# A change to a kernel

A Trainium2 kernel in raw Bass. Each change is traced through the code before it is run; then its result is given, and at the end why.

## The inputs

From the reference program:

~~~python
D_MODEL = 2048
BATCH = 1
SEQ = 256
DEPTH = 1
DEC_BATCH = 8
DEC_SEQ = 4
PAST_LEN = 2048
PAGE_SIZE = 128
HG_HEADS = 16
HG_DK = 128
HG_DV = 128
HG_CHUNK = 32
GDN_QK_HEADS = 16
GDN_V_HEADS = 32
GDN_DK = 128
GDN_DV = 128
GDN_CHUNK = 64
CONV_W = 4
D_FF = 4 * D_MODEL
NORM_EPS = 1e-6
HG_W = HG_HEADS * HG_DK
HG_VW = HG_HEADS * HG_DV
GDN_QK_W = GDN_QK_HEADS * GDN_DK
GDN_V_W = GDN_V_HEADS * GDN_DV
CONV_CH = 2 * GDN_QK_W + GDN_V_W
GDN_SCALE = GDN_DK ** -0.5
IN_SPLITS = (HG_W, HG_W, HG_VW, HG_VW, GDN_QK_W, GDN_QK_W, GDN_V_W, GDN_V_W, GDN_V_HEADS, GDN_V_HEADS, D_MODEL, D_MODEL)
N_IN = 4 * HG_W + 2 * GDN_QK_W + 2 * GDN_V_W + 2 * GDN_V_HEADS + 2 * D_MODEL
kernel_name = "hybrid_hgrn2_gdn_decoder_step"
_drawn_inputs = setup_inputs
def setup_inputs(seed: int = 0) -> dict:
    key = jax.random.key(seed)
    ks = jax.random.split(key, 24)
    f32 = jnp.float32
    def nrm(k, shape, scale):
        return jax.random.normal(k, shape, f32) * scale
    dt = jnp.exp(jax.random.uniform(ks[14], (DEPTH, GDN_V_HEADS), f32, math.log(1e-3), math.log(1e-1)))
    return {
        "x_prompt": nrm(ks[0], (BATCH, SEQ, D_MODEL), 1.0),
        "x_sample": nrm(ks[1], (DEC_BATCH, DEC_SEQ, D_MODEL), 1.0),
        "state_hgrn": nrm(ks[2], (DEPTH, DEC_BATCH, HG_HEADS, HG_DK, HG_DV), 0.5),
        "state_gdn": nrm(ks[3], (DEPTH, DEC_BATCH, GDN_V_HEADS, GDN_DK, GDN_DV), 0.1),
        "cache_conv": nrm(ks[4], (DEPTH, DEC_BATCH, CONV_W - 1, CONV_CH), 1.0),
        "c_prompt": nrm(ks[5], (BATCH, D_MODEL), 1.0),
        "c_sample": nrm(ks[6], (DEC_BATCH, D_MODEL), 1.0),
        "lb_logits": nrm(ks[7], (DEPTH + 1, HG_W), 0.1),
        "w_ada": nrm(ks[8], (DEPTH, D_MODEL, 6 * D_MODEL), 0.5 * D_MODEL ** -0.5),
        "b_ada": nrm(ks[9], (DEPTH, 6 * D_MODEL), 0.02),
        "norm_g": 1.0 + nrm(ks[10], (DEPTH, 4, D_MODEL), 0.02),
        "w_in": nrm(ks[11], (DEPTH, D_MODEL, N_IN), D_MODEL ** -0.5),
        "conv_w": nrm(ks[12], (DEPTH, CONV_W, CONV_CH), CONV_W ** -0.5),
        "A_log": jnp.log(jax.random.uniform(ks[13], (DEPTH, GDN_V_HEADS), f32, 1.0, 16.0)),
        "dt_bias": dt + jnp.log(-jnp.expm1(-dt)),
        "hg_norm_g": 1.0 + nrm(ks[15], (DEPTH, HG_DV), 0.02),
        "gdn_norm_g": 1.0 + nrm(ks[16], (DEPTH, GDN_DV), 0.02),
        "w_out_hg": nrm(ks[17], (DEPTH, HG_VW, D_MODEL), HG_VW ** -0.5),
        "w_out_gdn": nrm(ks[18], (DEPTH, GDN_V_W, D_MODEL), GDN_V_W ** -0.5),
        "w_o": nrm(ks[19], (DEPTH, D_MODEL, D_MODEL), D_MODEL ** -0.5),
        "w_up": nrm(ks[20], (DEPTH, D_MODEL, D_FF), D_MODEL ** -0.5),
        "w_down": nrm(ks[21], (DEPTH, D_FF, D_MODEL), D_FF ** -0.5),
    }
def setup_inputs(seed=0):
    import zlib
    import numpy as np
    out = dict(_drawn_inputs(seed))
    spreads = {}
    factors = {}
    for name, (base, spread) in spreads.items():
        noise = np.random.default_rng([zlib.crc32(name.encode()), seed]).standard_normal(out[name].shape)
        drawn = base * np.exp(spread * noise) if base else spread * noise
        out[name] = jnp.asarray(drawn.astype(out[name].dtype))
    for name, factor in factors.items():
        out[name] = (out[name] * factor).astype(out[name].dtype)
    return out
~~~

## The kernel

This version passes the check below. Parts that the changes do not touch are left out, as marked.

~~~python
from contextlib import ExitStack
import concourse.bass as bass
from concourse import mybir
F32 = mybir.dt.float32
F32R = mybir.dt.float32r
ALU = mybir.AluOpType
ACT = mybir.ActivationFunctionType
TABLE_SET = "natural_log_exp_and_others"
P = 128
RAW = 8
SPLIT = 4
PK = 4
# ... lines 13 to 46 left out
class At:
# ... lines 48 to 51 left out
    def piece(self, k, q):
# ... lines 53 to 62 left out
    def slot(self, k, ring):
        return (self.piece0 + k) % ring
# ... lines 65 to 70 left out
def hybrid_layer(nc, x_prompt, x_sample, state_hgrn, state_gdn, cache_conv, c_prompt, c_sample, lb_logits,
# ... lines 72 to 74 left out
    TP, D = x_prompt.shape[1:]
    NB, TS = x_sample.shape[:2]
    NS = NB * TS
    T = TP + NS
    KT = D // P
    HH = state_hgrn.shape[2]
    GH = state_gdn.shape[2]
    GJ = GH // 2
    HC, GC = 32, 64
# ... lines 84 to 88 left out
    NC = 1 + NB
# ... lines 90 to 104 left out
    S_BG = 0
# ... lines 106 to 122 left out
    ADA_BLOCKS = 2 * D // AW
    MIXED = (S_WA, S_WB1, S_WB2, S_WO)
    MIXED_BLOCKS = KT // MIXED_SLABS
    def pos(slab, n=0, slabs=0, mixed=False):
        before = sum(16 * MIXED_BLOCKS for stage in MIXED if stage + KT <= slab)
        return At(slab, n, slabs, before, mixed)
    ADA_PARTS = 8 * ADA_BLOCKS
    ADA_LOADS = 16 * ADA_PARTS // (RAW // 2)
    with ExitStack() as ctx:
# ... lines 132 to 136 left out
        sg = {n: ctx.enter_context(nc.semaphore(n)) for n in SIGNALS}
        sg.update({later: sg[earlier] for later, earlier in COUNTS_ON.items()})
        assert EARLIER == HH == KT
        raw_in = [ctx.enter_context(nc.semaphore(f"raw_in{i}")) for i in range(RAW // 2)]
# ... lines 141 to 145 left out
        ahi = sb("ahi", [P, KT, T], F32R)
        alo = sb("alo", [P, KT, T], F32R)
        ohi = sb("ohi", [P, KT, T], F32R)
        olo = sb("olo", [P, KT, T], F32R)
        vec = sb("vec", [P, 4, P])
# ... lines 151 to 164 left out
        tab = sb("tab", [P, GH, 31])
        with ExitStack() as front:
# ... lines 167 to 177 left out
            with ExitStack() as part:
                sb = scoped(part)
                xtok = sb("xtok", [P, 2, D])
                xs = sb("xs", [P, D])
                mod1 = sb("mod1", [P, 2 * KT, NC])
# ... lines 183 to 190 left out
                atmp = sb("atmp", [P, 2, T])
# ... lines 192 to 277 left out
        R = {b: ctx.enter_context(nc.psum_tensor(f"bank{b}", [P, 512], F32)) for b in range(2, 8)}
        block = ctx.enter_context(nc.Block())
        def halves(ap):
            return ap[:, 0:TP], ap[:, TP:T].rearrange("p (b t) -> p b t", t=TS)
# ... lines 282 to 291 left out
        mod_rows = {S_WA: htok[0:2 * NC].rearrange("p a c -> p (a c)"), S_WB1: gA[0:2 * NC].rearrange("p a c -> p (a c)"),
                    S_WB2: ytok[0:2 * NC].rearrange("p k a c -> p (k a c)"), S_WO: ytok[0:2 * NC].rearrange("p k a c -> p (k a c)")}
# ... lines 294 to 299 left out
        ada_bias = vec[:, 1, :]
        taps = vec[:, 2:4, :].rearrange("p a (c b) -> p (a c) b", b=2 * GJ + GH)
        TAIL = UW - NB * (3 + TS)
        @block.sync
        def _(sp):
            def ada(c, l):
                column = (c // 2 + (c % 2) * (KT // 4)) * AW
                if 8 * c + l >= 4:
                    sp.wait_ge(sg["ada_used"], 8 * c + l - 3)
# ... lines 309 to 321 left out
                sp.dma_start(rows[:, 2 + a, :], conv_w[0, 2 * a:2 * a + 2, :].rearrange("c (k p) -> (c k) p", p=P)).then_inc(sg["rows_in"], 16)
            for a in range(2):
                sp.dma_start(xtok[:, a, :], x_prompt[0, a * P:(a + 1) * P, :]).then_inc(sg["x_in"], 16)
            sp.dma_start(xs[0:NS, :], x_sample.rearrange("b t d -> (b t) d")).then_inc(sg["x_in"], 16)
            for c in range(ADA_BLOCKS):
                for l in range(4 if c == 0 else 0, 8):
                    ada(c, l)
# ... lines 329 to 335 stand in the diff
                for h in range(2):
                    piece = at.piece(k, 2 * h)
                    pair_free(at, piece)
                    s = at.slot(piece, RAW)
                    k0 = row + 8 * h
                    sp.dma_start(raw[:, s:s + 2].rearrange("p a k c -> p (a k) c"),
                                 weights[:, bass.ds(k0, 8) if not isinstance(k0, int) else slice(k0, k0 + 8),
                                         bass.ds(col, P)]).then_inc(raw_in[s // 2], 16)
                    for i in at.ada_after(k, h)[::2]:
                        piece = at.ada_piece(k, h, i)
                        pair_free(at, piece)
                        s = at.slot(piece, RAW)
# ... lines 348 to 366 left out
            slab(pos(S_BG), 0, win, 0, GB)
# ... lines 368 to 391 left out
            for h in range(2):
                at = pos(S_END)
                sp.wait_ge(sg["lo_made"], at.pieces_before(2 * h) - 6)
                s = at.slot(2 * h, RAW)
# ... lines 396 to 413 left out
        def _(pe):
# ... lines 415 to 424 left out
            def ada_turn(c):
                pe.wait_ge(sg["ada_rows"], c + 1)
                if c > 1:
                    pe.wait_ge(sg["ada_free"], c - 1)
                for q in range(4):
                    last = turn(R[6 + c % 2][:, q * NC:(q + 1) * NC], modrow[:, c % 2, q * P:(q + 1) * P], ident[0:NC, 0:NC])
                last.then_inc(sg["ada_turned"], 1)
            def x_turn(group):
                pe.wait_ge(sg["x_scaled"], 1)
# ... lines 434 to 440 stand in the diff
                    turn(bank[:, TP:TP + P], xs[:, j * P:(j + 1) * P], ident[:, :]).then_inc(sg["x_turned"], 1)
            pe.wait_ge(sg["cs_made"], 1)
            for c in range(ADA_BLOCKS):
                if c > 1:
                    pe.wait_ge(sg["ada_rows"], c - 1)
                for l in range(8):
                    pe.wait_ge(raw_in[l % 4], 32 * c + 16 * (l // 4) + 16)
                    for a in range(2):
                        last = mm(acc[c % 2][0:NC, :], cst[:, 2 * l + a, :],
                                  raw[:, 2 * (l % 4) + a].rearrange("p k c -> p (k c)"), start=(l + a == 0), stop=(l == 7 and a == 1))
                    last.then_inc(sg["ada_used"], 1)
# ... lines 452 to 457 left out
            def products(at, k, hi, lo, between=None, ready=None, block=None):
                bank = acc[at.bank(k)]
                pe.wait_ge(sg[f"acc_free{at.bank(k)}"], at.drained(k))
                for q in range(4):
                    pe.wait_ge(sg["lo_made"], at.pieces_before(at.piece(k, q)) + 1)
                    if ready:
                        pe.wait_ge(sg[ready], PK * q + PK)
                    s = at.slot(at.piece(k, q), SPLIT)
# ... lines 466 to 480 left out
            def mod_product(at, piece, kt):
                pe.wait_ge(sg["lo_made"], at.pieces_before(piece) + 1)
                s = at.slot(piece, SPLIT)
                mm(R[4][0:2 * NC, :], cs2[:, kt, :], whi[:, s].rearrange("p k c -> p (k c)"), start=(kt == 0), stop=False)
                mm(R[4][0:2 * NC, :], cs2[:, kt, :], wlo[:, s].rearrange("p k c -> p (k c)"), start=False,
                   stop=(kt == KT - 1)).then_inc(sg["piece_used"], 1)
            def mod_turn(slab):
                for q in range(4):
                    last = turn(R[7][:, 2 * q * NC:2 * (q + 1) * NC], mod_rows[slab][:, q * P:(q + 1) * P], ident[0:2 * NC, 0:2 * NC])
# ... lines 490 to 495 left out
            def bg_steps(s):
                if s == 10:
                    pe.wait_ge(sg["bg_made"], 1)
                    for a in range(3):
                        rows_ = P if a < 2 else NS
                        last = turn(R[4][0:rows_, 64 * a:64 * a + 64], bg[:, 0, a * P:a * P + rows_], ident[0:64, 0:64])
# ... lines 502 to 512 left out
            def hgrn_steps(s, n):
                if s == 0:
# ... lines 515 to 525 left out
                    mm(R[4][0:NS, TP:T], hX[:, 1, TP:T], hX[:, 0, TP:T], start=True, stop=True).then_inc(sg["h_turned"], 1)
# ... lines 527 to 597 left out
            def delta_second(s, n, halos):
# ... lines 599 to 621 left out
                if s == 3:
# ... lines 623 to 630 left out
                    mm(R[5][0:NS, 160:192], gkT[:, TP:T], gqT[:, TP:T], start=True, stop=True).then_inc(sg["g_kk"], 1)
# ... lines 632 to 720 left out
                if s in WS:
# ... lines 722 to 725 left out
                    rows_ = slice(0, GC if c == 2 else P)
# ... lines 727 to 756 left out
            def delta_body(first):
                def body(at, n):
# ... lines 759 to 762 left out
                    for k in range(6):
                        products(at, k, ahi, alo, between)
# ... lines 765 to 771 left out
            for k in range(6):
                products(pos(S_GB0), k, ahi, alo, lambda s: delta_second(s, GJ - 1, GJ))
            loop(pe, plain(ahi, alo), S_GB1, 2, (KT - 6) // 2)
# ... lines 775 to 784 left out
            for j in range(KT):
# ... lines 786 to 788 left out
                turn(R[3 + j % 2][:, TP:T], xin[0:NS, 2, j * P:(j + 1) * P], ident[0:NS, 0:NS]).then_inc(sg["w_xturned"], 1)
            sum_channels(2)
            with pe.Fori(0, FG) as g:
                with pe.Fori(0, KT // 2) as n:
                    at = pos(S_FF, n + g * KT, 2)
                    for k in range(2):
                        products(at, k, ahi, alo, ready="b_lo")
# ... lines 796 to 801 left out
            def result_turn(n):
                for k in range(2):
# ... lines 804 to 807 left out
                    turn(R[3 + k][0:NS, 2 * P:3 * P], tu[:, k, TP:T], ident[:, :]).then_inc(sg["y_turned"], 1)
# ... lines 809 to 813 left out
        def _(act):
# ... lines 815 to 817 left out
            f(ce[:, 0, 0:KT], R[3][:, 0:KT], ACT.Exp, scale=-1.0)
            f(ce[:, 0, 16:16 + P], R[3][:, P:2 * P], ACT.Exp, scale=-1.0).then_inc(sg["c_exp"], 1)
            act.wait_ge(sg["lb_diff"], 1)
            f(lbx[:, 2:4, :], lbx[:, 0:2, :], ACT.Exp).then_inc(sg["lb_exp"], 1)
            def ada_out(c):
                act.wait_ge(sg["ada_used"], 8 * c + 8)
                if c > 1:
# ... lines 825 to 833 stand in the diff
            for a in range(2):
                f(xjunk[:, :], xtok[:, a, :], ACT.Square, accum_out=xss[:, 0, a:a + 1]).then_inc(sg["pro_act"], 1)
                act.wait_ge(sg["pro_act"], a + 1)
            f(xjunk[0:NS, :], xs[0:NS, :], ACT.Square, accum_out=xss[0:NS, 0, 2:3]).then_inc(sg["pro_act"], 1)
            act.wait_ge(sg["pro_act"], 3)
            f(xss[:, 1, :], xss[:, 0, :], ACT.Ln, scale=1.0 / D, bias=eps[:, :]).then_inc(sg["pro_act"], 1)
            act.wait_ge(sg["pro_act"], 4)
            f(xss[:, 2, :], xss[:, 1, :], ACT.Exp, scale=-0.5).then_inc(sg["x_rs"], 1)
            act.wait_ge(sg["cs_made"], 1)
            f(cs2[:, :, 0:NC], cst[:, :, :], ACT.Copy).then_inc(sg["c_exp"], 1)
            ada_out(1)
            for group in range(ADA_BLOCKS // 2 - 1):
                a_out(group)
                ada_out(2 * group + 2)
                ada_out(2 * group + 3)
            def split_hi(at, k):
                k += AHEAD
                s, r = at.slot(k, SPLIT), at.slot(k, RAW)
                act.wait_ge(raw_in[r // 2], ADA_LOADS + at.loads_done(k))
                act.wait_ge(sg["piece_used"], atleast0(at.pieces_before(k) - SPLIT + 1))
                f(whi[:, s], raw[:, r], ACT.Copy).then_inc(sg["hi_made"], 1)
            def slab_done(at, k):
                act.wait_ge(sg["piece_used"], at.slab_end(k))
            def mod_out(at, k, q):
                if at.mixed and (k, q) == (MIXED_SLABS - 1, 2):
                    act.wait_ge(sg["piece_used"], at.pieces_before(at.piece(k, q)))
                    f(mod_rows[at.slab0][:, 0:AW], R[4][0:2 * NC, :], ACT.Copy).then_inc(sg["ada_rows"], 1)
            def slab_hi(at, k):
                for q in range(4):
                    split_hi(at, at.piece(k, q))
                    mod_out(at, k, q)
                    if q % 2 == 1:
                        for i in at.ada_after(k, q // 2):
# ... lines 867 to 874 stand in the diff
                    f(bg[0:GH, 1, :], acc[0][0:GH, 0:T], ACT.Exp, scale=-1.0).then_inc(sg["beta_exp"], 1)
                if s == 3:
                    act.wait_ge(sg["acc_free0"], 1)
                    f(bg[GH:2 * GH, 2, :], bg[GH:2 * GH, 1, :], ACT.Abs).then_inc(sg["soft_exp"], 1)
                    act.wait_ge(sg["soft_exp"], 1)
                    f(bg[GH:2 * GH, 3, :], bg[GH:2 * GH, 2, :], ACT.Exp, scale=-1.0)
                    f(bgc[GH:2 * GH, 2:3], bgc[GH:2 * GH, 1:2], ACT.Exp).then_inc(sg["soft_exp"], 1)
# ... lines 882 to 889 left out
            def sigmoid(buf, out, exp_done, log_done, result):
                act.wait_ge(*exp_done)
                f(buf, buf, ACT.Ln, bias=ones[:, 0:1]).then_inc(log_done[0], 1)
                act.wait_ge(*log_done)
                f(out, buf, ACT.Exp, scale=-1.0).then_inc(result, 1)
            def hgrn_own(at, s, i):
                if s == 8:
                    slab_done(at, 0)
                    act.wait_ge(sg[f"acc_free{at.bank(1)}"], at.drained(1))
                    f(he[:, :], acc[at.bank(0)][:, 0:T], ACT.Exp, scale=-1.0).then_inc(sg["h_qexp"], 1)
                    sigmoid(he[:, :], he[:, :], (sg["h_qexp"], i + 1), (sg["h_qden"], i + 1), sg["h_qrec"])
                if s == 16:
                    slab_done(at, 1)
                    act.wait_ge(sg[f"acc_free{at.bank(0)}"], at.drained(0) + 1)
                    f(he[:, :], acc[at.bank(1)][:, 0:T], ACT.Exp,
                      scale=-1.0).then_inc(sg[f"acc_free{at.bank(1)}"], 1)
# ... lines 906 to 910 left out
                if s == 22:
# ... lines 912 to 916 left out
                    f(hE[:, 1, :], hD[:, 0, :], ACT.Exp, scale=-1.0)
                    f(hE[:, 2, :], hG[:, :], ACT.Exp)
                    f(hE[:, 3, :], hD[:, 1, :], ACT.Exp).then_inc(sg["h_e"], 1)
                if s == 24:
                    slab_done(at, 2)
                    act.wait_ge(sg["h_turned"], i)
                    f(hi_[:, :], acc[at.bank(2)][:, 0:T], ACT.Copy).then_inc(sg[f"acc_free{at.bank(2)}"], 1)
                if s == 32:
                    slab_done(at, 3)
                    act.wait_ge(sg["h_f"], i + 1)
                    f(he[:, :], acc[at.bank(3)][:, 0:T], ACT.Exp, scale=-1.0).then_inc(sg["h_gexp"], 1)
                    sigmoid(he[:, :], he[:, :], (sg["h_gexp"], i + 1), (sg["h_gden"], i + 1), sg["h_grec"])
            def hgrn_prev(s, n):
                if s == 1:
                    act.wait_ge(sg["h_turned"], n + 1)
                    act.wait_ge(sg["h_o"], n)
                    f(htok[:, :, :], R[2][:, :].rearrange("p (a d) -> p a d", d=P), ACT.Copy)
                    f(htoks[0:NS, :, :], R[3][0:NS, 0:2 * P].rearrange("p (k d) -> p k d", d=P), ACT.Copy).then_inc(sg["h_tok"], 1)
# ... lines 935 to 938 left out
                if s == 20:
                    act.wait_ge(sg["h_ss"], n + 1)
                    act.wait_ge(sg["h_t1"], n)
                    f(hse[:, :], R[4][:, 0:T], ACT.Ln, scale=1.0 / P, bias=eps[:, :]).then_inc(sg["h_ssln"], 1)
                    act.wait_ge(sg["h_ssln"], n + 1)
                    f(hrs[:, :], hse[:, :], ACT.Exp, scale=-0.5).then_inc(sg["h_rs"], 1)
                if s == 23:
                    act.wait_ge(sg["h_out"], n + 1)
                    f(ohi[:, n, :] if isinstance(n, int) else ohi[:, bass.ds(n, 1), :].squeeze(1), hof[:, :], ACT.Copy).then_inc(sg["h_ohi"], 1)
# ... lines 948 to 958 left out
            def gate(at, k, g, pairs):
                slab_done(at, k)
                act.wait_ge(sg["t_out"], atleast0(g - 1))
                f(pa[:, k % 2, :], acc[at.bank(k)][:, 0:T], ACT.Exp,
                  scale=-1.0).then_inc(sg[f"acc_free{at.bank(k)}"], 1)
# ... lines 964 to 983 left out
            def delta_own(at, s, j):
                if s in (8, 16, 24, 32):
# ... lines 986 to 990 left out
                    f(sample_of(gU[:, k, :], TS)[:, :, 3:], src[:, TP:T].rearrange("p (b t) -> p b t", t=TS),
                      ACT.Copy).then_inc(sg[f"acc_free{at.bank(k)}"], 1)
                if s in (12, 20, 28, 36):
# ... lines 994 to 997 left out
                    f(gce[:, 0:CW], gca[:, 0:CW], ACT.Exp, scale=-1.0).then_inc(sg["g_cexp"], 1)
                    m = 4 * j + k + 1
                    sigmoid(gce[:, 0:CW], gce[:, 0:CW], (sg["g_cexp"], m), (sg["g_cden"], EARLIER + m), sg["g_crec"])
                if s == 43:
# ... lines 1002 to 1008 left out
                    f(gss[:, 1], gss[:, 0], ACT.Ln, bias=eps[:, :]).then_inc(sg["g_ssln"], 1)
                    act.wait_ge(sg["g_ssln"], EARLIER + j + 1)
                    f(gss[:, 2], gss[:, 1], ACT.Exp, scale=-0.5).then_inc(sg["g_rs"], 1)
                    act.wait_ge(sg["g_tail_turned"], j + 1)
                    act.wait_ge(sg["g_tail_stored"], 96 * j)
                    f(gto[:, :, :], R[6][0:27, :].rearrange("p (k d) -> p k d", d=P), ACT.Copy).then_inc(sg["g_tail_out"], 1)
# ... lines 1015 to 1023 left out
                if s in (42, 48):
# ... lines 1025 to 1028 left out
                    f(gce[:, 0:T], acc[at.bank(4 + k)][:, 0:T], ACT.Exp, scale=-1.0).then_inc(sg["g_zexp"], 1)
# ... lines 1030 to 1034 left out
            def delta_prev(s, n, slot):
                if s == 0:
                    act.wait_ge(sg["g_qk_turned"], n + 1)
                    f(gqT[:, :], R[7][:, 0:T], ACT.Copy)
                    f(gkT[:, :], R[4][:, 0:T], ACT.Copy).then_inc(sg["g_qkt"], 1)
# ... lines 1040 to 1058 left out
                if s == 12:
                    act.wait_ge(sg["g_uts"], EARLIER + n + 1)
                    f(gQW[:, :, :, 1, :], R[7][:, 0:2 * NS].rearrange("p (e b t) -> p e b t", e=2, t=TS), ACT.Copy,
                      scale=-1.0).then_inc(sg["g_qw"], 1)
                if s == 14:
                    act.wait_ge(sg["g_sw"], n + 1)
                    act.wait_ge(sg["g_oadd"], EARLIER + n)
                    f(gqws[:, :].rearrange("p e b k t -> p (e b k t)"), R[4][:, 0:128], ACT.Copy).then_inc(sg["g_qws"], 1)
                if s == 17:
                    act.wait_ge(sg["g_vtt"], n + 1)
                    f(gvns[0:NS, :, :], R[5][0:NS, 0:2 * P].rearrange("p (e v) -> p e v", v=P), ACT.Copy).then_inc(sg["g_vns"], 1)
                if s == 26:
                    act.wait_ge(sg["g_w"], n + 1)
                    f(gPU[:, :, :], R[3][:, :].rearrange("p (q s) -> p q s", s=P), ACT.Copy, scale=-1.0).then_inc(sg["g_wcp"], 1)
                if s in VN:
# ... lines 1074 to 1076 left out
                    f(gvn[r0:r0 + GC, a], (R[2], R[6])[a][r0:r0 + GC, 0:2 * P].rearrange("p (e v) -> p e v", v=P),
                      ACT.Copy).then_inc(sg["g_vn"], 1)
# ... lines 1079 to 1086 left out
                if s == 44:
                    act.wait_ge(sg["g_oss"], n + 1)
                    act.wait_ge(sg["g_olo"], n)
                    for e in range(2):
                        f(gn2[:, e, :], (R[7], R[4])[e][:, 0:T], ACT.Ln, scale=1.0 / P, bias=eps[:, :]).then_inc(sg["g_ossln"], 1)
                    act.wait_ge(sg["g_ossln"], 2 * n + 2)
                    f(gn1[:, :, :], gn2[:, :, :], ACT.Exp, scale=-0.5).then_inc(sg["g_ors"], 1)
                if s == 47:
                    act.wait_ge(sg["g_out"], EARLIER + n + 1)
                    f(ohi[:, bass.ds(2 * slot, 2), :] if not isinstance(slot, int) else ohi[:, 2 * slot:2 * slot + 2, :],
                      gn2[:, :, :], ACT.Copy).then_inc(sg["g_ohi"], 1)
# ... lines 1098 to 1107 left out
            def first_half(at, n):
                for k in range(MIXED_SLABS):
# ... lines 1110 to 1112 left out
                    f(pb[:, k % 2, :], acc[at.bank(k)][:, 0:T], ACT.Copy).then_inc(sg[f"acc_free{at.bank(k)}"], 1)
# ... lines 1114 to 1124 left out
            def both(at, n):
                for k in range(MIXED_SLABS):
                    slab_hi(at, k)
                    act.wait_ge(sg["t_s3"], MIXED_SLABS * n + k + 1)
                    f(block_of(mhi, 2 * n, k), tt[:, k % 2, :], ACT.Copy).then_inc(sg["m_hi"], 1)
            mixed_loop(act, both, S_WB2)
            def mixed(at, n):
                for k in range(MIXED_SLABS):
                    slab_hi(at, k)
                    slab_done(at, k)
                    act.wait_ge(sg["w_sum"], atleast0(MIXED_SLABS * n + k - 1))
                    f(block_of(mix, 2 * n, k), acc[at.bank(k)][:, 0:T], ACT.Copy)
                    f(tt[:, k % 2, :], acc[at.bank(k)][:, 0:T], ACT.Square).then_inc(sg[f"acc_free{at.bank(k)}"], 1)
            mixed_loop(act, mixed, S_WO, apart=1)
            def norm(v):
                act.wait_ge(sg["w_ss"], v)
                act.wait_ge(sg["w_t1"], EARLIER + KT * (v - 1))
                f(tsum2[:, :], R[2][:, 0:T], ACT.Ln, scale=1.0 / D, bias=eps[:, :]).then_inc(sg["w_ln"], 1)
                act.wait_ge(sg["w_ln"], v)
                f(trs[:, :], tsum2[:, :], ACT.Exp, scale=-0.5).then_inc(sg["w_rs"], 1)
# ... lines 1145 to 1152 left out
            with act.Fori(0, KT // 2) as n:
                for k in range(2):
                    act.wait_ge(sg["b_tmp"], EARLIER + 2 * n + k + 1)
                    f(block_of(ahi, n, k), tin[:, k, 1, :], ACT.Copy).then_inc(sg["b_hi"], 1)
            def up(g):
                with act.Fori(0, KT // 2) as n:
                    at = pos(S_FF, n + g * KT, 2)
                    for k in range(2):
                        slab_hi(at, k)
# ... lines 1162 to 1165 left out
                        f(block_of(ohi, n, k), tu[:, k, :], ACT.Copy).then_inc(sg["f_hi"], 1)
            with act.Fori(0, FG - 1) as g:
                up(g)
                with act.Fori(0, KT // 2) as n:
                    for k in range(2):
                        slab_hi(pos(S_FF, n + g * KT + KT // 2, 2), k)
            up(FG - 1)
            with act.Fori(0, KT // 2) as n:
                at = pos(S_FF, n + FG * KT - KT // 2, 2)
                for k in range(2):
                    slab_hi(at, k)
# ... lines 1177 to 1180 left out
            def result_out(n):
                for k in range(2):
                    act.wait_ge(sg["y_turned"], 2 * n + k + 1)
                    act.wait_ge(sg["y_stored"], 32 + 64 * n)
                    f(ytok[:, k, 0:2, :], R[3 + k][:, 0:TP].rearrange("p (a d) -> p a d", d=P), ACT.Copy)
                    f(ytok[0:NS, k, 2, :], R[3 + k][0:NS, TP:TP + P], ACT.Copy).then_inc(sg["y_out"], 1)
            repeat(act, result_out, KT // 2)
        @block.vector
        def _(dve):
            ts, tt_, stt, rec = nc.vector.tensor_scalar, nc.vector.tensor_tensor, nc.vector.scalar_tensor_tensor, nc.vector.reciprocal
            copy = nc.vector.tensor_copy
            MUL, ADD, SUB = ALU.mult, ALU.add, ALU.subtract
            steps = [0]
            def step(ins):
                steps[0] += 1
                ins.then_inc(sg["pro_dve"], 1)
# ... lines 1197 to 1211 stand in the diff
            l0, l1 = vec[:, 0, 4 * KT:5 * KT], vec[:, 0, 5 * KT:6 * KT]
            step(tt_(lbx[:, 4, :], l0, l1, ALU.max))
            step(tt_(lbx[:, 0, :], l0, lbx[:, 4, :], SUB))
            tt_(lbx[:, 1, :], l1, lbx[:, 4, :], SUB).then_inc(sg["lb_diff"], 1)
            dve.wait_ge(sg["lb_exp"], 1)
            step(tt_(lbx[:, 4, :], lbx[:, 2, :], lbx[:, 3, :], ADD))
            step(rec(lbx[:, 5, :], lbx[:, 4, :]))
            step(tt_(lbt[:, :, 0], lbx[:, 2, :], lbx[:, 5, :], MUL))
            step(ts(lbt[:, :, 1], lbt[:, :, 0], -1.0, 1.0, MUL, ADD))
# ... lines 1221 to 1223 left out
            ts(xs[0:NS, :], xs[0:NS, :], xss[0:NS, 2, 2:3], None, MUL).then_inc(sg["x_scaled"], 1)
            dve.wait_ge(sg["c_exp"], 2)
            tt_(cs2[:, :, NC:2 * NC], cst[:, :, :], cs2[:, :, 0:NC].bitcast(F32), SUB).then_inc(sg["cs_made"], 1)
            def ada_add(c):
                j = 4 * (c // 2) + (c % 2) * KT
                dve.wait_ge(sg["ada_turned"], c + 1)
                tt_(mod1[:, j:j + 4, :], R[6 + c % 2][:, 0:4 * NC].rearrange("p (q v) -> p q v", v=NC),
                    vec[:, 1, j:j + 4].unsqueeze(2).to_broadcast([P, 4, NC]), ADD).then_inc(sg["ada_free"], 1)
                dve.wait_ge(sg["ada_free"], c + 1)
            def modulate(out, src, scale, shift, inner, last):
                po, so = halves(out)
                ps_, ss_ = halves(src)
                ts(po, ps_, scale(0), shift(0), MUL, ADD)
                tt_(so, ss_, scale(1), MUL).then_inc(sg[inner[0]], 1)
                dve.wait_ge(sg[inner[0]], inner[1])
                tt_(so, so, shift(1), ADD).then_inc(sg[last], 1)
            def mods(j):
                return lambda part: mod1[:, j, 0:1] if part == 0 else mod1[:, j, 1:NC].unsqueeze(2).to_broadcast([P, NB, TS])
            def a_tiles(group):
# ... lines 1243 to 1256 stand in the diff
                a_tiles(group)
            ada_add(ADA_BLOCKS - 2)
            def split_lo(at, k):
                k += AHEAD
                s, r = at.slot(k, SPLIT), at.slot(k, RAW)
                dve.wait_ge(sg["hi_made"], at.pieces_before(k) + 1)
                dve.wait_ge(sg["piece_used"], atleast0(at.pieces_before(k) - SPLIT + 1))
                tt_(wlo[:, s], raw[:, r], whi[:, s].bitcast(F32), SUB).then_inc(sg["lo_made"], 1)
            def slab_lo(at, k):
                for q in range(4):
                    split_lo(at, at.piece(k, q))
# ... lines 1268 to 1270 left out
            def mod_add(at, n):
# ... lines 1272 to 1274 left out
                bias = vec[:, 1, bass.ds(4 * b, 4)] if not isinstance(b, int) else vec[:, 1, 4 * b:4 * b + 4]
                both_ = R[7][:, 0:8 * NC].rearrange("p (q h v) -> p q h v", q=4, h=2)
                tt_(m, both_[:, :, 0, :], bias.unsqueeze(2).to_broadcast([P, 4, NC]), ADD).then_inc(sg["ada_free"], 1)
                dve.wait_ge(sg["ada_free"], 2 * b - ADA_BLOCKS + 1)
                tt_(m, m, both_[:, :, 1, :], ADD).then_inc(sg["ada_free"], 1)
            def mod_scaled(stage, j, g, plus_one):
                done = mixed_block(stage, MIXED_BLOCKS)
                dve.wait_ge(sg["ada_free"], 2 * done - ADA_BLOCKS)
                m = mod[:, (j - 2) * KT:(j - 1) * KT, :]
                if plus_one:
                    step(ts(m, m, 1.0, None, ADD))
                step(tt_(m, m, vec[:, 0, g * KT:(g + 1) * KT].unsqueeze(2).to_broadcast([P, KT, NC]), MUL))
            def drained(at, k):
                dve.wait_ge(sg[f"acc_free{at.bank(k)}"], at.drained(k) + 1)
            for k in range(AHEAD):
                split_lo(pos(S_BG), k - AHEAD)
# ... lines 1291 to 1296 stand in the diff
                last = nc.vector.memset(htoks[rows_, :, :], 0.0)
            last.then_inc(sg["tab_made"], 1)
            lo_, hi2 = slice(0, GH), slice(GH, 2 * GH)
            def bg_steps(s):
                if s == 2:
                    dve.wait_ge(sg["beta_exp"], 1)
                    dve.wait_ge(sg["small_in"], 32)
                    dve.wait_ge(sg["consts_made"], 2)
                    ts(bg[hi2, 1, :], acc[0][hi2, 0:T], bgc[hi2, 0:1], None, ADD).then_inc(sg["acc_free0"], 1)
                    step(ts(bg[lo_, 2, :], bg[lo_, 1, :], 1.0, None, ADD))
                    step(rec(bg[lo_, 0, :], bg[lo_, 2, :]))
# ... lines 1308 to 1310 left out
                if s == 6:
                    dve.wait_ge(sg["acc_free0"], 1)
                    dve.wait_ge(sg["soft_ln"], 1)
                    step(ts(bg[hi2, 3, :], bg[hi2, 1, :], 0.0, None, ALU.max))
                    step(tt_(bg[hi2, 4, :], bg[hi2, 3, :], bg[hi2, 2, :], ADD))
                    ts(bg[hi2, 0, :], bg[hi2, 4, :], bgc[hi2, 2:3], -1.0, MUL, MUL).then_inc(sg["bg_made"], 1)
                if s == 11:
                    dve.wait_ge(sg["bg_turned"], 1)
                    step(copy(bgT[:, 0:2, :], R[4][:, 0:128].rearrange("p (a h) -> p a h", h=2 * GH)))
                    step(copy(bgT[0:NS, 2, :], R[4][0:NS, 128:192]))
# ... lines 1321 to 1326 left out
                if s in (25, 27, 29):
# ... lines 1328 to 1332 left out
                    copy(tab[0:m, :, a], bgT[0:m, a, 0:GH])
                    copy(tab[0:m, :, 12 + a], bgT[0:m, a, GH:2 * GH])
                    for k in range(2):
                        copy(tab[0:m, :, 3 + 3 * k + a], sums[:, k])
                    for c in range(2 if a < 2 else 0):
                        ts(tab[:, :, 27 + 2 * a + c], sums[:, 1], cm64[:, c:c + 1], None, MUL)
                    step(tt_(tab[0:m, :, 9 + a], bgT[0:m, a, 0:GH], sums[:, 0], MUL))
                if s == 31:
                    copy(tab[:, :, 15:27], bgs[:, 192:576].rearrange("p (c h) -> p h c", h=GH)).then_inc(sg["tab_made"], 1)
            def at_chunk(ap, which):
                p_, s_ = ap[:, 0:TP].rearrange("p (c t) -> p c t", t=HC), ap[:, TP:T].rearrange("p (b t) -> p b t", t=TS)
                kp, ks = (HC // 2, TS // 2) if which == "middle" else (HC - 1, TS - 1)
                return (p_[:, :, kp:kp + 1].to_broadcast([P, NHC, HC]), s_[:, :, ks:ks + 1].to_broadcast([P, NB, TS]))
            def by_chunk(ap):
                return ap[:, 0:TP].rearrange("p (c t) -> p c t", t=HC), ap[:, TP:T].rearrange("p (b t) -> p b t", t=TS)
# ... lines 1348 to 1380 left out
            def hgrn_prev(at, s, n):
                if s == 1:
# ... lines 1383 to 1386 left out
                    tt_(hAT[0:NS, TP:T], R[4][0:NS, TP:T], smask[:, :], MUL).then_inc(sg["h_at"], 1)
# ... lines 1388 to 1404 left out
                if s == 21:
                    dve.wait_ge(sg["h_rs"], n + 1)
                    stt(ht1[:, :], R[7][:, 0:T], vec[:, 0, 6 * KT:6 * KT + 1], hrs[:, :], MUL, MUL).then_inc(sg["h_t1"], 1)
# ... lines 1408 to 1411 left out
                if s == 24:
# ... lines 1413 to 1415 left out
                    tt_(o_, hof[:, :], h_.bitcast(F32), SUB).then_inc(sg["h_olo"], 1)
# ... lines 1417 to 1467 left out
            def delta_own(at, s, j):
# ... lines 1469 to 1503 left out
                if s == 41:
# ... lines 1505 to 1507 left out
                    copy(gsc[:, :, :], head(tab, 2 * j, 2)).then_inc(sg["g_sc"], 1)
# ... lines 1509 to 1536 left out
            def delta_prev(s, n, slot):
# ... lines 1538 to 1552 left out
                if s == 7:
                    dve.wait_ge(sg["g_l1"], EARLIER + n + 1)
                    tt_(gUi[:, :, :], ident[:, :].unsqueeze(1).to_broadcast([P, 4, P]), R[2][:, :].rearrange("p (q s) -> p q s", s=P), SUB)
                    tt_(gUs[0:NS, :, :], ident[0:NS, 0:NS].unsqueeze(1).to_broadcast([NS, 2, NS]),
                        R[4][0:NS, 0:2 * NS].rearrange("p (e s) -> p e s", s=NS), SUB).then_inc(sg["g_u1"], 1)
                if s in UT:
# ... lines 1559 to 1565 left out
                    tt_(gUi[:, :, :], gUi[:, :, :], R[2][:, :].rearrange("p (q s) -> p q s", s=P), SUB).then_inc(sg["g_unew"], 1)
                    if l < 5:
                        dve.wait_ge(sg["g_tnew"], 4 * n + l - 1)
                        tt_(gT[:, :, :], gT[:, :, :], R[6][:, :].rearrange("p (q s) -> p q s", s=P), SUB).then_inc(sg["g_tnew"], 1)
# ... lines 1570 to 1600 left out
                if s == 46:
# ... lines 1602 to 1605 left out
                    stt(go[:, :, :], go[:, :, :], vec[:, 0, 6 * KT + 1:6 * KT + 2], gn1[:, :, :], MUL, MUL).then_inc(sg["g_ot1"], 1)
                    dve.wait_ge(sg["g_ot1"], EARLIER + n + 1)
                    tt_(gn2[:, :, :], go[:, :, :], gz[:, :, :], MUL).then_inc(sg["g_out"], 1)
                if s == 47:
                    dve.wait_ge(sg["g_ohi"], n + 1)
                    tt_(head(olo, 2 * slot, 2), gn2[:, :, :], head(ohi, 2 * slot, 2).bitcast(F32), SUB).then_inc(sg["g_olo"], 1)
# ... lines 1612 to 1635 left out
            def both(at, n):
                for k in range(MIXED_SLABS):
# ... lines 1638 to 1649 left out
                    tt_(block_of(mlo, 2 * n, k), tt[:, e, :], block_of(mhi, 2 * n, k).bitcast(F32), SUB).then_inc(sg["m_lo"], 1)
# ... lines 1651 to 1705 left out
            def feed_lo(n):
                for k in range(2):
                    dve.wait_ge(sg["b_hi"], 2 * n + k + 1)
                    tt_(block_of(alo, n, k), tin[:, k, 1, :], block_of(ahi, n, k).bitcast(F32), SUB).then_inc(sg["b_lo"], 1)
# ... lines 1710 to 1730 left out
            def up(g):
                with dve.Fori(0, KT // 2) as n:
                    at = pos(S_FF, n + g * KT, 2)
                    for k in range(2):
# ... lines 1735 to 1741 left out
                        tt_(block_of(olo, n, k), tu[:, k, :], block_of(ohi, n, k).bitcast(F32), SUB).then_inc(sg["f_lo"], 1)
# ... lines 1743 to 1780 left out
        def _(pool):
            pt, ps = nc.gpsimd.tensor_tensor, nc.gpsimd.tensor_scalar
            MUL, SUB = ALU.mult, ALU.subtract
            steps = [0]
            def step(ins):
                steps[0] += 1
                ins.then_inc(sg["const_step"], 1)
                pool.wait_ge(sg["const_step"], steps[0])
            def keep(view, pattern, base, by_row):
                step(nc.gpsimd.affine_select(out=view, in_=view, compare_op=ALU.is_ge, fill=0.0, base=base,
# ... lines 1791 to 1795 left out
            step(nc.gpsimd.memset(ones[:, :], 1.0))
# ... lines 1797 to 1800 left out
            step(nc.gpsimd.memset(levm[:, :, :], 1.0))
            nc.gpsimd.memset(reset[:, 0:TP].rearrange("p (c t) -> p c t", t=HC)[:, :, 0:1], 0.0)
            nc.gpsimd.memset(reset[:, TP:T].rearrange("p (c t) -> p c t", t=TS)[:, :, 0:1], 0.0)
# ... lines 1804 to 1831 left out
            def spread(n):
                pool.wait_ge(sg["h_tok"], n + 1)
                pool.wait_ge(sg["h_ds"], n)
                for a in range(2):
                    pt(hiX[:, a], htok[:, 2 + a, :].unsqueeze(1).to_broadcast([P, P // HC, P]),
                       cm32[:, :].unsqueeze(2).to_broadcast([P, P // HC, P]), MUL)
                pt(hiXs[0:NS, :, :], htoks[0:NS, 1, :].unsqueeze(1).to_broadcast([NS, NB, P]),
                   cm4[:, :].unsqueeze(2).to_broadcast([NS, NB, P]), MUL).then_inc(sg["h_spread"], 1)
            def decayed(i):
                pool.wait_ge(sg["h_e"], i + 1)
                pool.wait_ge(sg["h_k"], i + 1)
                pool.wait_ge(sg["h_o"], i)
                pt(hX[:, 2, :], hq[:, :], hE[:, 2, :], MUL)
                pt(hX[:, 3, :], hk[:, :], hE[:, 3, :], MUL).then_inc(sg["h_decayed_p"], 1)
            def store(n):
                pool.wait_ge(sg["h_new"], 8 * (n + 1))
                out = hg_prompt[0, 0].rearrange("h d v -> d h v")
# ... lines 1849 to 1854 stand in the diff
            def hgrn(n):
                spread(n)
                store(n)
                load_state(n + 1)
                decayed(n + 1)
            repeat(pool, hgrn, HH - 1)
            spread(HH - 1)
# ... lines 1862 to 1895 left out
            places = (slice(0, 1), slice(1, 2), slice(2, 4))
# ... lines 1897 to 1912 left out
            def own(j):
# ... lines 1914 to 1916 left out
                def g_of(rows_, a):
# ... lines 1918 to 1950 left out
            def prev(n, between=None):
# ... lines 1952 to 1956 left out
                pt(gTs[:, :, :], ident[0:NS, 0:NS].unsqueeze(1).to_broadcast([NS, 2, NS]), glevs[:, 0], SUB).then_inc(sg["g_t1"], 1)
# ... lines 1958 to 1962 left out
                pt(gats[0:NS, :, :], gGRs[:, 1], gQKms[:, :].unsqueeze(1).to_broadcast([NS, 2, NS]), MUL).then_inc(sg["g_attn"], 1)
# ... lines 1964 to 1969 left out
                for e in range(2):
                    pt(gS0[:, e], gS0[:, e], gsc[:, e, 19:27].unsqueeze(2).to_broadcast([P, NB, P]), MUL).then_inc(sg["g_sdec"], 1)
# ... lines 1972 to 1974 left out
                for e in range(2):
                    pool.wait_ge(sg["g_dss"], 2 * n + e)
                    pt(gvX[0:NS, :, :], gvns[0:NS, e, :].unsqueeze(1).to_broadcast([NS, NB, P]),
                       cm4[:, :].unsqueeze(2).to_broadcast([NS, NB, P]), MUL).then_inc(sg["g_vx"], 1)
# ... lines 1979 to 2059 left out
~~~

## The check

Each version is built for the chip and then run in the instruction-level simulator with its race detector on. The run must end, and the outputs must be finite and agree with the reference within bounds. A version can fail by a data race, a semaphore race, a deadlock, NaN or inf, wrong values, a read of memory that it has not written, or a refusal by the build. The simulator fills memory that was never written with NaN and refuses most reads of bytes that still belong to an earlier tile. The race detector takes semaphore waits and drains, with what follows from them, as order. Queue order serves between TensorE's matmuls and transposes, except in the row-tile case below; on another engine it does not order a compute instruction's write after an earlier compute instruction's read, whatever the distance. It also counts as data races, when nothing orders them, two engines on one PSUM bank and 32-partition quadrant, reads included; two matmuls from different row tiles of one tiling mode into one bank and quadrant; and two Pool instructions in which different Q7 cores both read or both write the same 16 partitions, the cores being counted from each operand's start partition. A wait on an engine's compute instruction covers its earlier compute instructions. Most reads of SBUF or PSUM bytes last written under another tensor's name are refused, padding included.

## Change 1, to the kernel above

~~~diff
--- before.py
+++ after.py
@@ -329,7 +329,7 @@
             def pair_free(at, piece):
                 free = at.pieces_before(piece) - 6
                 if isinstance(free, int) and free <= 0:
-                    sp.wait_ge(sg["ada_used"], ADA_PARTS)
+                    sp.wait_ge(sg["ada_used"], ADA_PARTS - RAW // 2 + at.slot(piece, RAW) // 2 + 1)
                 else:
                     sp.wait_ge(sg["lo_made"], free)
             def slab(at, k, weights, row, col, block=None):
@@ -434,7 +434,7 @@
                 pe.wait_ge(sg["vec_made"], 1)
                 for j in range(4 * group, 4 * group + 4):
                     if group > 0:
-                        pe.wait_ge(sg["a_tmp"], j - 3)
+                        pe.wait_ge(sg["a_hi"], j - 3)
                     bank = R[2 + j % 4]
                     for a in range(2):
                         turn(bank[:, a * P:(a + 1) * P], xtok[:, a, j * P:(j + 1) * P], ident[:, :])
@@ -825,9 +825,12 @@
                     act.wait_ge(sg["ada_turned"], c - 1)
                 f(modrow[:, c % 2, :], acc[c % 2][0:NC, :], ACT.Copy).then_inc(sg["ada_rows"], 1)
             def a_out(group):
+                act.wait_ge(sg["x_scaled"], 2 + group)
                 for j in range(4 * group, 4 * group + 4):
+                    act.wait_ge(sg["x_turned"], j + 1)
+                    f(ahi[:, j, 0:TP], R[2 + j % 4][:, 0:TP], ACT.Identity, scale=mod1[:, KT + j, 0:1], bias=mod1[:, j, 0:1])
                     act.wait_ge(sg["a_tmp"], j + 1)
-                    f(ahi[:, j, :], atmp[:, j % 2, :], ACT.Copy).then_inc(sg["a_hi"], 1)
+                    f(ahi[:, j, TP:T], atmp[:, j % 2, TP:T], ACT.Copy).then_inc(sg["a_hi"], 1)
             ada_out(0)
             act.wait_ge(sg["x_in"], 48)
             act.wait_ge(sg["rows_zeroed"], 1)
@@ -867,8 +870,10 @@
                             split_hi(at, at.ada_piece(k, q // 2, i))
             for k in range(AHEAD):
                 split_hi(pos(S_BG), k - AHEAD)
+            split_hi(pos(S_BG), 0)
             a_out(ADA_BLOCKS // 2 - 1)
-            slab_hi(pos(S_BG), 0)
+            for k in range(1, 4):
+                split_hi(pos(S_BG), k)
             def bg_steps(s):
                 if s == 1:
                     slab_done(pos(S_BG), 0)
@@ -1197,15 +1202,15 @@
                 dve.wait_ge(sg["pro_dve"], steps[0])
             nc.vector.memset(rows[:, :, :], 0.0)
             nc.vector.memset(xss[:, :, :], 1.0).then_inc(sg["rows_zeroed"], 1)
-            nc.vector.memset(tab[:, :, :], 0.0)
-            for rows_ in (slice(NS, 2 * NS), slice(2 * NS, P)):
-                nc.vector.memset(xs[rows_, :], 0.0)
             dve.wait_ge(sg["c_exp"], 1)
             step(ts(ce[:, 1, :], ce[:, 0, :], 1.0, None, ADD))
             step(rec(ce[:, 2, :], ce[:, 1, :]))
             tt_(cst[:, :, 0], R[3][:, 0:KT], ce[:, 2, 0:KT], MUL)
             tt_(cst[:, :, 1:NC], R[3][:, P:2 * P].rearrange("p (b k) -> p k b", k=KT),
                 ce[:, 2, 16:16 + P].rearrange("p (b k) -> p k b", k=KT), MUL).then_inc(sg["cs_made"], 1)
+            nc.vector.memset(tab[:, :, :], 0.0)
+            for rows_ in (slice(NS, 2 * NS), slice(2 * NS, P)):
+                nc.vector.memset(xs[rows_, :], 0.0)
             dve.wait_ge(sg["vec_turned"], 1)
             copy(vec[:, :, :], R[2][:, :].rearrange("p (q c) -> p q c", c=P)).then_inc(sg["vec_made"], 1)
             dve.wait_ge(sg["vec_made"], 1)
@@ -1243,14 +1248,13 @@
                 j0 = 4 * group
                 m = mod1[:, KT + j0:KT + j0 + 4, :]
                 step(ts(m, m, 1.0, None, ADD))
-                step(tt_(m, m, vec[:, 0, j0:j0 + 4].unsqueeze(2).to_broadcast([P, 4, NC]), MUL))
+                tt_(m, m, vec[:, 0, j0:j0 + 4].unsqueeze(2).to_broadcast([P, 4, NC]), MUL).then_inc(sg["x_scaled"], 1)
+                dve.wait_ge(sg["x_scaled"], 2 + group)
                 for j in range(j0, j0 + 4):
                     dve.wait_ge(sg["x_turned"], j + 1)
-                    dve.wait_ge(sg["a_hi"], max(j - 1, 0))
+                    dve.wait_ge(sg["a_lo"], max(j - 1, 0))
                     steps[0] += 1
                     modulate(atmp[:, j % 2, :], R[2 + j % 4][:, 0:T], mods(KT + j), mods(j), ("pro_dve", steps[0]), "a_tmp")
-                    dve.wait_ge(sg["a_hi"], j + 1)
-                    tt_(alo[:, j, :], atmp[:, j % 2, :], ahi[:, j, :].bitcast(F32), SUB).then_inc(sg["a_lo"], 1)
             for group in range(ADA_BLOCKS // 2 - 1):
                 ada_add(2 * group)
                 ada_add(2 * group + 1)
@@ -1291,6 +1295,7 @@
             ada_add(ADA_BLOCKS - 1)
             a_tiles(ADA_BLOCKS // 2 - 1)
             slab_lo(pos(S_BG), 0)
+            dve.wait_ge(sg["a_lo"], KT)
             for rows_ in (slice(NS, 2 * NS), slice(2 * NS, P)):
                 nc.vector.memset(hiXs[rows_, :, :], 0.0)
                 nc.vector.memset(hAT[rows_, TP:T], 0.0)
@@ -1849,6 +1854,10 @@
                 out = out[:, n, :] if isinstance(n, int) else out[:, bass.ds(n, 1), :].squeeze(1)
                 pool.dma_start(out, hS[:, NHC - 1, :]).then_inc(sg["h_stored"], 16)
                 pool.dma_start(head_of(hg_sample, n), hSn[:, :, :]).then_inc(sg["h_stored"], 16)
+            for j in range(KT):
+                pool.wait_ge(sg["a_hi"], j + 1)
+                pool.wait_ge(sg["a_tmp"], j + 1)
+                pt(alo[:, j, :], atmp[:, j % 2, :], ahi[:, j, :].bitcast(F32), SUB).then_inc(sg["a_lo"], 1)
             pool.wait_ge(sg["tab_made"], 1)
             load_state(0)
             decayed(0)
~~~

### Trace

1. Hunks in the diff's order.
- `pair_free`: the `ada_used` threshold, SP loads into `raw`.
- `x_turn`: the bank-free wait goes from `a_tmp` to `a_hi`, banks `R[2..5]`.
- `a_out`: ACT waits `x_scaled` and `x_turned`. It reads `R[2 + j % 4][:, 0:TP]` and `mod1`, writes `ahi[:, j, 0:TP]`, and copies only columns TP:T from `atmp`.
- `split_hi(pos(S_BG), 0)` moves ahead of the last `a_out`.
- DVE memsets of `tab` and `xs` move after `cs_made`.
- `a_tiles`: the scale multiply increments `x_scaled` instead of `pro_dve`, the `atmp` reuse wait becomes `a_lo`, and the `alo` subtraction goes.
- DVE waits `a_lo` >= KT before the `hiXs`/`hAT` memsets.
- Pool gains the `alo` loop.

2. `pair_free`. With AW = 512 (the width of the 4 by 128 turn in `ada_turn`), ADA_BLOCKS = 8 and ADA_PARTS = 64. The last block's parts l = 4..7 read pairs 0..3 through `raw[:, 2 * (l % 4) + a]`, and their `ada_used` values are 61, 62, 63, 64. The new threshold is 64 - 4 + pair + 1, which gives 61 for pair 0 and 64 for pair 3. Each is exactly the last reader of that pair. The branch is taken only for `free <= 0`, the first four pairs. This one holds.

3. `x_scaled` counts. The first increment is the `xs` scaling, value 1. Group 0's multiply makes 2 and group 3's makes 5. ACT waits `2 + group`, i.e. 2..5. Does that cover the shift columns `mod1[:, j, 0:1]` too? Group 0's shifts come from `ada_add(0)` and its scales from `ada_add(1)`, each closed by `dve.wait_ge(sg["ada_free"], c + 1)` before the multiply. For group 3, `ada_add(6)` and `ada_add(7)` both precede `a_tiles(3)`. The scale and bias reads are ordered. `pro_dve` loses one increment and `steps[0]` loses one as well, so `modulate`'s inner threshold still matches.

4. `x_turn` reuse. For j = 4 the wait is `a_hi` >= 1. That increment is on ACT's `ahi[:, 0, TP:T]` copy, which follows `act.wait_ge(sg["a_tmp"], 1)` and the Identity read of R[2] in ACT's order. A wait on an engine's compute instruction covers its earlier compute instructions, so both ACT's read and DVE's reads of R[2] end before the new turn. At j = 15 the wait is `a_hi` >= 12, which covers j = 11, the last user of R[5]. PE against the two readers is ordered.

5. Are the two readers ordered against each other? Take j = 0. ACT:
`act.wait_ge(sg["x_scaled"], 2)`, `act.wait_ge(sg["x_turned"], 1)`, then `f(ahi[:, 0, 0:TP], R[2][:, 0:TP], ACT.Identity, ...)`.
DVE:
`dve.wait_ge(sg["x_scaled"], 2)`, `dve.wait_ge(sg["x_turned"], 1)`, `dve.wait_ge(sg["a_lo"], 0)`, then in `modulate` `ts(po, ps_, ...)` reading R[2][:, 0:256] and `tt_(so, ss_, ...)` reading R[2][:, 256:288].
Both engines are released by the same two semaphores. ACT's `a_tmp` wait stands after its PSUM read, so it does not put DVE's read first. DVE's only signal traceable back to ACT is `a_lo` >= 0, which is empty.

6. Middle trip, j = 6, bank R[4]. DVE waits `a_lo` >= 5, meaning Pool finished j = 4, which needed `a_hi` >= 5. That orders ACT's work on j = 4, not on j = 6. ACT's read of j = 6 follows its own `a_tmp` >= 6 wait of j = 5, so DVE's j = 5 is done, but DVE's j = 6 can be running. Last trip, j = 15, R[5]: DVE waits `a_lo` >= 14 (tile 13), while ACT has seen `a_tmp` >= 15 (tile 14). Tile 15 is unordered again. So all sixteen tiles have ACT and DVE reading the same bank in all four quadrants with nothing between them. The Trainium skill's PSUM page says a ScalarE read beside a VectorE read on one bank and quadrant raises `PSUM_COLLISION`, even for reads alone, and that colliding readers mostly get wrong data. In the passing code ACT touched only `atmp` here, so this pair is new.

7. Could a left-out line order them? The bodies of `a_out`, `a_tiles` and `modulate` are fully printed, with no gap between the waits and the reads. None can.

8. `atmp` ring and Pool. DVE's write of slot j % 2 waits `a_lo` >= j - 1, so Pool has finished tile j - 2, and Pool's `a_hi` wait covers ACT's read. Pool waits `a_hi` and `a_tmp` at j + 1, covering both parts of `ahi` and `atmp`. Its operands are all SBUF, which Pool may use.

9. Deadlock. Pool's loop comes before its `tab_made` wait, and `tab_made` comes after DVE's `a_lo` >= KT wait, so there is no cycle there. Pool's constant section is partly left out. The moved `split_hi(pos(S_BG), 0)` needs raw loads and an early `piece_used` threshold; AHEAD and `At` are left out. With AHEAD = 3 the threshold is 0, and pieces needing `piece_used` follow `a_out`. The order is consistent with progress.

10. Values. Identity computes scale * x + bias on ACT with one rounding, DVE with its own. `alo` is `atmp - ahi`, so the sum is still `atmp`. The operands are fp32 [P, 1] pointers, legal on ACT. The moved memsets of `tab` and `xs` rows precede `vec_made` and `x_scaled`, on which PE waits before reading `xs`.

11. Weighing. Counts, ring reuse, the moved loads and the values close. The one fault is the unordered pair of reads on banks R[2] to R[5] by ACT's Identity and DVE's `modulate`. It first arises at tile 0 in the prologue, and both sides are released by the same events, so they very likely overlap too. The forecast is a data race, reported as a PSUM bank conflict.

Verdict before the run: it fails with a data race (chance of passing: 4 in 100).

### Result

The version failed with a data race.

~~~text
PsumBankConflict: PSUM bank conflict (core 0): DVE READ(bank2) and the earlier Activation READ(bank2) both use PSUM bank 2, partitions 0-31, and nothing orders them: the earlier instruction is Activation instruction #12 and engine DVE is only synchronized with Activation instructions through #11.
Prior Instruction I-7738 : ACT Activation wait:S[x_turned]>=1 out=[dt.float32r@ahi_set:[[4608, 128], [1, 256]]] in=[dt.float32@bank2_set:[[512, 128], [1, 256]], dt.float32@mod1_set:[[288, 128], [1, 1]], dt.float32@mod1_set+144:[[288, 128], [1, 1]], 0] func=ActivationFunctionType.Identity 
Current Instruction I-11260 : DVE TensorScalarPtr wait:S[a_lo]>=0 out=[dt.float32@atmp_set:[[576, 128], [1, 256]]] in=[dt.float32@bank2_set:[[512, 128], [1, 256]], dt.float32@mod1_set+144:[[288, 128], [1, 1]], dt.float32@mod1_set:[[288, 128], [1, 1]]] op0=AluOpType.mult reverse0=False op1=AluOpType.add reverse1=False apply_transpose=False is_tensor_scalar_addr=False is_scalar_tensor_tensor=False is_tensor_tensor_scan=False negate_second_output=False 
~~~

## Trying a fix

Steps 5 and 6 name it: the message's I-7738 is ACT's tile-0 Identity, I-11260 DVE's `ts` in `modulate`, both reading bank 2. The repair puts ACT's existing `a_tmp` >= j + 1 wait before its Identity, which covers all sixteen tiles and four banks.

~~~diff
--- before.py
+++ after.py
@@ -829,6 +829,6 @@
                 for j in range(4 * group, 4 * group + 4):
                     act.wait_ge(sg["x_turned"], j + 1)
+                    act.wait_ge(sg["a_tmp"], j + 1)
                     f(ahi[:, j, 0:TP], R[2 + j % 4][:, 0:TP], ACT.Identity, scale=mod1[:, KT + j, 0:1], bias=mod1[:, j, 0:1])
-                    act.wait_ge(sg["a_tmp"], j + 1)
                     f(ahi[:, j, TP:T], atmp[:, j % 2, TP:T], ACT.Copy).then_inc(sg["a_hi"], 1)
             ada_out(0)
~~~

`a_tmp` stands on the last instruction of `modulate`, so both DVE reads precede ACT's. DVE's next use of the bank follows `a_hi` through PE and `x_turned`. No count changes; DVE at tile j needs only tile j - 2 from Pool, so no cycle arises. The remaining risk lies behind the first fault: the value of AHEAD for the moved `split_hi`, Pool's left-out section, and reuse of the freed front buffers. Chance of passing: 85 in 100.

The patched version passed the check.

The run confirms the reordered wait and, with it, the Identity path's values within the bounds; the patched version was not run on a chip. The patch cures the fault and keeps every part of the change. It gives up the overlap of ACT's Identity with DVE's `modulate` on the same tile. The opposite order would need a new signal on the Identity, since `a_hi` itself follows `a_tmp`.

## Why change 1 failed

The rule comes from the check: two engines may not use one PSUM bank and 32-partition quadrant unordered, reads included. Before the change, only DVE read the x tile from its bank, and ACT reached the data through `atmp`, behind `a_tmp`.

A chip is exposed too: the PSUM page of the Trainium skill has unordered ScalarE and VectorE reads colliding there. Whether these two reads overlap in time on a chip was not run.

The trace in hindsight. The forecast was right. Step 5 decided it by quoting both engines' waits for j = 0 and finding `a_lo` >= 0 empty; the thresholds of step 6 for j = 6 and j = 15 recount the same. One sentence of step 5 is false: `a_lo` is not DVE's only signal traceable back to ACT, since `ada_turned` follows PE's wait on ACT's `ada_rows`. Those signals stop short of the tile's Identity read, so the conclusion stands.

Step 9 rested on a guess, "With AHEAD = 3", since that value and `At` are left out. The patched version keeps the earlier `split_hi(pos(S_BG), 0)`, the Pool `alo` loop, the `pair_free` thresholds, the moved memsets and the Identity path. What steps 2, 3, 4, 8, 9 and 10 concluded about their order, progress and values is therefore borne out in the simulator. The trace named no second fault, and the run showed none.

To carry over. When a change gives a second engine its own read of a PSUM bank and 32-partition quadrant that another engine already uses, look for waits that put one access after the other. A shared wait on the TensorE producer does not order the two against each other, and reads collide too.
